# A change to a kernel

A Trainium2 kernel in raw Bass. Each change is traced through the code before it is run; then its result is given, and at the end why.

## The inputs

From the reference program:

~~~python
D_MODEL = 1024
BATCH = 1
SEQ = 256
DEPTH = 2
CTX_LEN = 256
GRID_W = 64
RET_HEADS = 4
RET_DK = 128
RET_DV = 128
RET_W = RET_HEADS * RET_DV
RET_CHUNK = 128
NA_HEADS = 8
NA_DH = 64
NA_W = NA_HEADS * NA_DH
NA_WIN_ROWS = 8
NA_WIN_COLS = 16
NA_ROW_BLOCK = 8
GQA_HEADS = 8
GQA_KV_HEADS = 2
GQA_DH = 64
GQA_W = GQA_HEADS * GQA_DH
GQA_KV_W = GQA_KV_HEADS * GQA_DH
Q_BLOCK = 128
ROPE_THETA = 10000.0
EPS = 1e-6
N_BRANCH = 3
IN_SPLITS = (RET_W, RET_W, RET_W, RET_W, NA_W, NA_W, NA_W, NA_W, GQA_W, GQA_KV_W, GQA_KV_W, GQA_W, N_BRANCH * D_MODEL)
IN_COLS = 4 * RET_W + 4 * NA_W + 2 * GQA_W + 2 * GQA_KV_W + N_BRANCH * D_MODEL
N_MIXERS = 2
N_A = (DEPTH + 1) // 2
N_B = DEPTH // 2
D_FF = 2816
LRU_WIDTH = D_MODEL
LRU_HEADS = 16
LRU_HEAD_DIM = LRU_WIDTH // LRU_HEADS
LRU_C = 8.0
CONV_WIDTH = 4
SG_WIDTH = D_MODEL
SG_HEADS = 8
SG_HEAD_DIM = SG_WIDTH // SG_HEADS
CHUNK = 128
NORM_EPS = 1e-6
_drawn_inputs = setup_inputs
def setup_inputs(seed=0):
    out = dict(first_inputs(seed))
    for name, value in second_inputs(seed + 1).items():
        if name != "x":
            out[name + "_2"] = value
    return out
def setup_inputs(seed=0):
    import zlib
    import numpy as np
    out = dict(_drawn_inputs(seed))
    spreads = {}
    factors = {'norm_w': 2.894,
     'ret_gn_w': 5.487,
     'na_rpb': 8.0,
     'q_norm_w': 8.0,
     'k_norm_w': 8.0,
     'rec_gate_a_b_2': 60.81,
     'rec_gate_x_b_2': 32.919,
     'sg_v_norm_2': 3.601}
    for name, (base, spread) in spreads.items():
        noise = np.random.default_rng([zlib.crc32(name.encode()), seed]).standard_normal(out[name].shape)
        drawn = base * np.exp(spread * noise) if base else spread * noise
        out[name] = jnp.asarray(drawn.astype(out[name].dtype))
    for name, factor in factors.items():
        out[name] = (out[name] * factor).astype(out[name].dtype)
    return out
~~~

## The kernel

This version passes the check below. Parts that the changes do not touch are left out, as marked.

~~~python
from contextlib import ExitStack
import numpy as np
import concourse.bass as bass
from concourse import mybir
F32 = mybir.dt.float32
F32R = mybir.dt.float32r
ALU = mybir.AluOpType
ACT = mybir.ActivationFunctionType
AX_X = mybir.AxisListType.X
P = 128
D = 1024
KC = D // P
SEQ = 256
BOTH = 2 * SEQ
DEPTH = 2
GRID_W = 64
# ... lines 17 to 21 left out
RAW = 6
# ... lines 23 to 25 left out
IN_AT = dict(zip(
    "rq rk rv rg nq nk nv ng gq gk gv gg mg".split(),
# ... lines 28 to 41 stand in the diff
            found = [tile] + ada[:count]
            del ada[:count]
# ... lines 44 to 67 stand in the diff
                out += [("ffn_g", layer, f, i), ("ffn_u", layer, f, i)]
            out += [("ffn_o", layer, f, r) for r in range(FC)]
# ... lines 70 to 75 left out
TILES = tile_order()
NT = len(TILES)
SPLIT_TILES = [t for t, tile in enumerate(TILES) if tile[0] != "ada"]
# ... lines 79 to 98 left out
        elif kind in ("gq", "gg"):
            out[t] = column_tile(a["w_in"][layer], IN_AT[kind] + GQA_COLS[n])
        elif kind in IN_AT:
# ... lines 102 to 104 left out
        elif kind in ("w_na_o", "w_ret_o"):
# ... lines 106 to 108 left out
        elif kind in ("ffn_g", "ffn_u"):
# ... lines 110 to 131 left out
PARAMS = [("c", 8), ("c_ctx", 8), ("ada_b", 48), ("norm_w", 16), ("ret_gn_w", 8), ("q_norm_w", 2), ("k_norm_w", 2),
# ... lines 133 to 135 left out
PARAM_AT = dict(zip([n for n, _ in PARAMS], np.cumsum([0] + [w for _, w in PARAMS]).tolist()))
# ... lines 137 to 180 left out
class Step:
    def __init__(self, kind, n, rows=None, m_spread=None, spread=None, chunks=None, first=None, last=None,
                 units=None, how=None, add_n=None, at=None, b=None, base=None, before=None, bias=None, blocks=None,
                 bn_at=None, br=None, branch=None, c=None, cols=None, dc=None, evac=None, f=None,
                 first_half=None, g=None, gate=None, h=None, half_n=None, hp=None, j=None, job=None, k=None,
                 key_at=None, keys=None, layer=None, live=None, m=None, m_n=None, mixer=None, norm=None,
                 o_use=None, outs=None, part=None, s_use=None, slot=None, src=None, t=None,
                 t_use=None, t_uses=None, tile=None, turn=None, u=None, up=None, what=None, out=None):
        self.kind, self.n = kind, n
        self.rows, self.m_spread, self.spread = rows, m_spread, spread
        self.chunks, self.first, self.last, self.units, self.how = chunks, first, last, units, how
        self.add_n, self.at, self.b, self.base = add_n, at, b, base
        self.before, self.bias, self.blocks, self.bn_at = before, bias, blocks, bn_at
        self.br, self.branch, self.c, self.cols = br, branch, c, cols
        self.dc, self.evac, self.f, self.first_half = dc, evac, f, first_half
        self.g, self.gate, self.h, self.half_n = g, gate, h, half_n
        self.hp, self.j, self.job, self.k = hp, j, job, k
        self.key_at, self.keys, self.layer, self.live = key_at, keys, layer, live
        self.m, self.m_n, self.mixer, self.norm = m, m_n, mixer, norm
        self.o_use, self.outs, self.part, self.s_use = o_use, outs, part, s_use
        self.slot, self.src, self.t = slot, src, t
        self.t_use, self.t_uses, self.tile, self.turn = t_use, t_uses, tile, turn
        self.u, self.up, self.what, self.out = u, up, what, out
class Schedule:
    def __init__(self):
        self.steps = []
# ... lines 207 to 211 left out
        self.hold = True
        self.half = 0
# ... lines 214 to 220 stand in the diff
        n = self.counts.get(kind, 0)
        self.counts[kind] = n + 1
        return n
    def use(self, bank):
        n = self.uses.get(bank, 0)
        self.uses[bank] = n + 1
        return n
    def add(self, kind, **fields):
        step = Step(kind=kind, n=self.count(kind), **fields)
        self.steps.append(step)
        return step
# ... lines 232 to 237 left out
    def flush(self):
        self.steps += self.lagged
        self.lagged = []
    def split_ahead(self, t):
        if self.hold:
            return
        done = t - sum(tile[0] == "ada" for tile in TILES[:t])
        while self.split_n < min(NS, done + self.ahead + 1):
            n = SPLIT_TILES[self.split_n]
            since = sum(tile[0] != "ada" for tile in TILES[max(n - RAW + 1, 0):t])
            if n >= RAW and not since and self.split_n > done:
                break
            self.add("split", t=n)
            self.split_n += 1
    def fill(self, slots=1):
        for _ in range(slots):
# ... lines 254 to 260 left out
    def later(self, parts, add_step):
        self.due.append([parts, add_step])
# ... lines 263 to 300 left out
    def close_pair(self):
# ... lines 302 to 304 left out
        self.split_ahead(self.tile - 1)
# ... lines 306 to 311 stand in the diff
                   first_half=first_half, half_n=self.count("half") if first_half else None, **fields)
        base = 0 if blocks == KC else 4 * self.half
# ... lines 314 to 319 stand in the diff
        for part in (parts if blocks == KC else (2, 2)):
            self.add("product", job=job, at=at, part=part, base=base)
            at += part
# ... lines 323 to 332 stand in the diff
    groups = []
    first = {"h": h_norm}
    def src():
        return dict(src="h", norm=first.pop("h", None))
    def proj(what, n):
        return s.product(what, n=n, **src())
    def key(name, g, job=None):
        g.k_job = s_add_evac(job or proj(name, BOTH), "key", g)
    def value(name, g, job=None, wait=2, bank="M"):
        job = job or proj(name, BOTH)
        g.v_evac = s.add_after_split("value_rows", job=job, g=g)
        def turn():
            use = s.use(bank)
            g.v_turn = s.add("value_turn", evac=g.v_evac, g=g, m=use if bank == "M" else None,
                             t_use=use if bank == "T" else None)
        s.later(wait, turn)
# ... lines 349 to 353 left out
        job = proj(name, live)
# ... lines 355 to 362 left out
    def softmax_units(g):
# ... lines 364 to 391 left out
        after = dict(zip(units, units[1:] + [None]))
# ... lines 393 to 402 left out
        slots = [lambda: scores(units[0]), rest, lambda: s.add("scale_probs", u=units[0])]
# ... lines 404 to 416 left out
    def retention_units(g):
        def slot(j):
            def run():
# ... lines 420 to 438 left out
    for c in range(4):
        g = new_group("na", c)
        g.bias = s.bias.pop(c) if c in s.bias else s.add("bias", layer=layer, c=c)
# ... lines 442 to 451 left out
        if layer == 0 and c == 0:
# ... lines 453 to 477 stand in the diff
    def merge(branch, q, last_out):
        br = ("na", "ret", "gqa").index(branch)
        mg = []
# ... lines 481 to 488 stand in the diff
            job = s.product(f"w_{branch}_o", n=live, src=f"o_{branch}", blocks=4, norm=None, parts=None,
                            outs=last_out)
            st = s.add("merge", job=job, dc=dc, br=br, gate=mg[i], cols=live,
                       add_n=s.count("add") if br else None, m_n=s.count("m") if br == 2 else None)
            merged["mg"][dc % 2] = st
    na = [g for g in groups if g.branch == "na"]
# ... lines 495 to 499 left out
    def norm_job(name, g, what, n):
        job = proj(name, n)
# ... lines 502 to 506 left out
        def spread(st):
            st.spread = s.add("head_spread", norm=st, g=g, what=what, cols=n, m=s.use("M"))
            s.later(1, lambda: rotate(st))
        def rotate(st):
            rot = s.add("rotate", norm=st, g=g, what=what, m=s.use("M"))
            if what == "key":
                g.k_rot = rot
            else:
# ... lines 515 to 532 stand in the diff
        s.background = [rest] * (5 if layer else 3) * (c == 0) + softmax_units(g)
        if c == 3:
            merge("ret", 3, ret[-1])
    gqa = [g for g in groups if g.branch == "gqa"]
# ... lines 537 to 543 left out
    if layer:
# ... lines 545 to 547 left out
        for dc in range(KC):
# ... lines 549 to 553 left out
            if dc >= 3:
                norm_part(s, norm, dc - 3)
        return norm
    norm = new_norm(s, live)
    for dc in range(KC):
        job = s.product("w_out", n=live, src="m", norm=None)
        up = s.add("gated_residual", job=job, dc=dc, layer=layer, cols=live)
# ... lines 561 to 582 stand in the diff
    if norm.part is None:
        norm.m, norm.part = s.use("M"), 0
    s.add("norm_part", norm=norm, at=i)
def norm_mean(s, norm):
# ... lines 587 to 593 left out
def square(s, norm, k, chunks, up, after_split=False):
    add = s.add_after_split if after_split else s.add
# ... lines 596 to 600 left out
    st = add("square", norm=norm, k=k, blocks=chunks, up=up, first=i == 0, last=last, slot=i % 2,
             before=norm.units[i - 2] if i >= 3 and not on_pe else None, outs=None,
             add_n=s.count("sq_add") if summed else None)
# ... lines 604 to 620 left out
    st = s.add("normed", norm=norm, k=k, h=s.count("h") if split else None)
    if split:
        st.how = shift_by(norm, k)
        st.at = s.count("shift_" + st.how)
# ... lines 625 to 637 left out
    norm.how, norm.layer = "ada", 0
# ... lines 639 to 680 left out
    for layer in range(DEPTH):
# ... lines 682 to 693 left out
    for layer in range(DEPTH):
# ... lines 695 to 710 left out
    ffn = s.add("ffn", t=s.tile, norm=norm, job=s.uses["G"], s_use=s.uses["S"])
    s.tile += 2 * FC
    s.split_n += 2 * FC + 1
    after = new_norm(s, SEQ, how, weight, adds)
# ... lines 715 to 745 left out
        job = s.product("rec_r", n=SEQ, src="h", norm=None, bank="S" if n == 3 else "G")
# ... lines 747 to 750 left out
        job = s.product("rec_y", n=SEQ, src="h", norm=None)
# ... lines 752 to 754 left out
        for _ in range(3):
# ... lines 756 to 842 left out
    after = new_norm(s, SEQ, "h", weight, "dve")
# ... lines 844 to 865 left out
        job = s.product("sg_v", n=SEQ, src="h", norm=None, bank="S" if n == 3 else "G")
        s.add("sg_v", job=job, c=n, norm=norm)
        up = s.add_after_split("sg_gelu", c=n)
        square(s, vnorm, n, 1, up, after_split=True)
# ... lines 870 to 872 left out
        job = s.product("sg_u", n=SEQ, src="h", norm=None)
# ... lines 874 to 894 left out
def block_kernel(nc, weights, first, params, consts, tokens, rpb, gate_a, gate_x, spatial, spatial_b, out):
    schedule = build_schedule()
    steps = schedule.steps
    ctx = ExitStack()
    with ctx:
        def sb(name, shape, dt=F32, stack=None):
            return (stack or ctx).enter_context(nc.sbuf_tensor(name, shape, dt))
        def sem(name):
            return ctx.enter_context(nc.semaphore(name))
# ... lines 904 to 906 left out
        raw = sb("raw", [P, RAW, D], stack=ring)
# ... lines 908 to 914 left out
        c_silu = sb("c_silu", [P, KC, 32])
        ada = sb("ada", [P, DEPTH, 24, 2])
# ... lines 917 to 926 left out
        square = sb("square", [P, 2, BOTH])
# ... lines 928 to 936 left out
        def hb(name, shape, dt=F32, stack=None):
            return sb(name, shape, dt, stack or hybrid)
# ... lines 939 to 944 left out
        bias = hb("bias", [P, 2, 2, 6 * GRID_W])
# ... lines 946 to 964 left out
        m_hi = hb("m_hi", [P, KC, BOTH], F32R, attention)
        m_lo = hb("m_lo", [P, KC, BOTH], F32R, attention)
        attention.close()
        early = hb("early", [P, 10, D], stack=attention)
        attention.close()
        hb("reserved", [P, 8 * BOTH + 4 * BOTH + 2 * BOTH + BOTH + 4 * BOTH + 12 * P])
# ... lines 971 to 982 stand in the diff
        mean_var = hb("mean_var", [P, 4, 2])
        ret_rs = hb("ret_rs", [P, 4])
        hybrid.close()
        branch_sum = square
# ... lines 987 to 1014 left out
        bank = [ctx.enter_context(nc.psum_tensor(f"bank{i}", [P, 512], F32)) for i in range(8)]
        G, S, T, O, M = bank[0:2], bank[2:4], bank[4:6], bank[6], bank[7]
        raw_landed = [sem(f"raw_landed{i}") for i in range(RAW)]
        g_free = [sem("g_free0"), sem("g_free1")]
        s_free = [sem("s_free0"), sem("s_free1")]
        t_free = [sem("t_free0"), sem("t_free1")]
# ... lines 1021 to 1023 left out
        tile_used = sem("tile_used")
        half_used = sem("half_used")
        s_full = sem("s_full")
        t_full = sem("t_full")
# ... lines 1028 to 1036 left out
        tok_landed = [sem(f"tok_landed{i}") for i in range(4)]
        c_zero = sem("c_zero")
# ... lines 1039 to 1044 stand in the diff
        prescaled = sem("prescaled")
        shifted = sem("shifted")
        set_up_dve = sem("set_up_dve")
        set_up_act = sem("set_up_act")
# ... lines 1049 to 1055 left out
        h_lo_ready = sem("h_lo_ready")
# ... lines 1057 to 1186 left out
        Q_SCALE = {"na": DH ** -0.5, "ret": 1.0}
        K_SCALE = {"na": 1.0, "ret": float(np.float32(P) ** np.float32(-0.5))}
        DECAY = 3 * P
        out_bank = [M, T[0], T[1], O]
        s_jobs = [st.job for st in steps if st.kind == "product" and st.at == 0 and st.job.s_use is not None]
# ... lines 1192 to 1198 stand in the diff
            for i in (0, 1, 3):
                sp.dma_start(x[:, 2 * i:2 * i + 2, :], tokens[:, 2 * i:2 * i + 2, :]).then_inc(tok_landed[i], 16)
            for k in range(KC):
                for c in range(2):
                    sp.dma_start(first_tiles[2 * k + c], first[2 * k + c, :, :]).then_inc(first_landed[k], 16)
                if k == 0:
                    for t in range(2):
                        sp.dma_start(raw[:, t, :], weights[t, :, :]).then_inc(raw_landed[t], 16)
            for t in range(2, RAW):
                sp.dma_start(raw[:, t, :], weights[t, :, :]).then_inc(raw_landed[t], 16)
            sp.dma_start(con[:, EARLY:], consts[:, EARLY:]).then_inc(tab_landed, 16)
            full = NT // RAW
            with sp.Fori(0, full - 1) as r:
                for i in range(RAW):
                    sp.wait_ge(tile_used, r * RAW + (i + 1))
                    sp.dma_start(raw[:, i, :], weights[r * RAW + (RAW + i), :, :]).then_inc(raw_landed[i], 16)
            for t in range(full * RAW, NT):
                sp.wait_ge(tile_used, t - RAW + 1)
                sp.dma_start(raw[:, t % RAW, :], weights[t, :, :]).then_inc(raw_landed[t % RAW], 16)
# ... lines 1218 to 1220 left out
            sp.wait_ge(cols_stored, 16 * KC // 2)
        @block.gpsimd
# ... lines 1223 to 1228 stand in the diff
            def bias_step(st):
                slot = st.c % 2
                if reader[slot] is not None:
# ... lines 1232 to 1239 stand in the diff
                if st.n == 0:
                    pool.wait_ge(h_lo_ready, KC)
# ... lines 1242 to 1247 stand in the diff
                fwd, bwd, cross, cross_b = (decay_s[:, i, :] for i in range(4))
                pool.affine_select(out=fwd, in_=fwd, compare_op=ALU.is_ge, fill=0.0, base=-P,
# ... lines 1250 to 1255 left out
            def ret_out_step(st):
# ... lines 1257 to 1260 left out
            def rotate_step(st):
# ... lines 1262 to 1264 left out
            def merge_step(st):
# ... lines 1266 to 1269 left out
                pool.tensor_tensor(v, v, branch_sum[:, st.dc % 2, 0:st.cols], ALU.add).then_inc(added, 1)
# ... lines 1271 to 1274 left out
            def norm_mean_step(st):
                pool.wait_ge(set_up_pool, 2)
                row_rstd_of(st.norm.m, st.norm.cols // P)
            def head_norm_step(st):
                row_rstd_of(st.m, 2 * st.cols // P)
            def square_step(st):
# ... lines 1281 to 1287 left out
            def ffn_step(st):
# ... lines 1289 to 1292 left out
                def scale(i, r=None):
# ... lines 1294 to 1310 left out
            def mixer_parameters(st):
                if st.n % 2:
                    return
                pool.wait_ge(h_lo_ready, st.norm.chunks[KC - 1].h + 1)
# ... lines 1315 to 1322 left out
                else:
# ... lines 1324 to 1330 stand in the diff
                if st.kind == "scores" and st.u.bias:
                    reader[st.u.g.c % 2] = 2 * st.u.bias_n + 1
                if st.kind in run:
                    run[st.kind](st)
        @block.scalar
        def _(act):
# ... lines 1337 to 1341 left out
            nc.scalar.activation(c_silu[:, :, 0], P_("c"), ACT.Silu).then_inc(set_up_act, 1)
            nc.scalar.activation(c_silu[:, :, 1], P_("c_ctx"), ACT.Silu).then_inc(set_up_act, 1)
# ... lines 1344 to 1346 left out
            def split(t):
                if t >= NT:
                    return
                act.wait_ge(raw_landed[t % RAW], 16 * (t // RAW + 1))
                n = SPLIT_NO[t]
# ... lines 1352 to 1357 stand in the diff
                act.wait_ge(set_up_act, 4)
                nc.scalar.activation(lam[:, 1, :], lam[:, 0, :], ACT.Exp, scale=-1.0).then_inc(set_up_act, 1)
                act.wait_ge(set_up_act, 5)
                act.wait_ge(set_up_dve, 1)
                nc.scalar.activation(lam[:, 0, :], lam[:, 1, :], ACT.Ln, bias=lam[:, 2, 0:1]).then_inc(set_up_act, 1)
            def square_step(st):
# ... lines 1364 to 1381 left out
            def normed_step(st):
# ... lines 1383 to 1387 left out
                if norm.layer:
                    act.wait_ge(ada_set, sections[1, 0])
                for j in range(2):
                    at = slice(SEQ * j, SEQ * j + SEQ)
                    ins = nc.scalar.activation((m if st.how == "act" else h_hi)[:, k, at], m[:, k, at], ACT.Identity,
                                               bias=ada[:, norm.layer, k, j:j + 1],
                                               scale=1.0 if st.how == "mult" else ada_a[:, k, j:j + 1])
# ... lines 1395 to 1399 left out
                nc.scalar.activation(h_hi[:, k, :], m[:, k, :], ACT.Copy).then_inc(h_hi_ready, 1)
            def evacuate_step(st):
                g, n = st.g, st.job.cols
                act.wait_ge(*complete(st.job))
                dst = g_buf(g, "q" if st.what == "query" else "k")
                scale = (Q_SCALE if st.what == "query" else K_SCALE)[g.branch]
                nc.scalar.activation(dst[:, 0, 0:n], G[st.job.n % 2][:, 0:n], ACT.Copy, scale=scale)\
                    .then_inc(qk_hi, 1)
            def rotate_step(st):
                dst, n = g_buf(st.g, "k" if st.what == "key" else "q"), st.norm.cols
                act.wait_ge(rot_sum, st.n + 1)
                nc.scalar.activation(dst[:, 0, 0:n], head_out[:, st.n % 2, 0:n], ACT.Copy).then_inc(rot_hi, 1)
# ... lines 1412 to 1516 left out
            def conv_step_act(st):
# ... lines 1518 to 1521 left out
                nc.scalar.activation(r_conv[:, c, :], r_pad[:, c, 0:SEQ], ACT.Identity, bias=par[:, b:b + 1],
                                     scale=par[:, at:at + 1]).then_inc(conv_tap, 1)
# ... lines 1524 to 1532 left out
            def rec_root_step(st):
                act.wait_ge(root_in, st.c + 1)
                v = th[:, 2 * st.c:2 * st.c + 2, :]
                nc.scalar.activation(v, v, ACT.Sqrt, scale=-1.0).then_inc(root_out, 1)
# ... lines 1537 to 1541 left out
            def rec_high_step(st):
                act.wait_ge(mix_ready, st.c + 1)
                nc.scalar.activation(mix_hi[:, 2 * st.c:2 * st.c + 2, :], mix_t[:, :, :], ACT.Copy).then_inc(mix_hi_ready, 1)
            def mix_split(c, n):
                act.wait_ge(mix_ready, n + 1)
                nc.scalar.activation(mix_hi[:, c, :], mix_t[:, n % 2, :], ACT.Copy).then_inc(mix_hi_ready, 1)
# ... lines 1548 to 1555 left out
            def sg_turn_step(st):
                act.wait_ge(t_full, st.t_use + 1)
                nc.scalar.activation(sg_vt[:, st.c % 2, :], T[st.t_use % 2][:, 0:SEQ], ACT.Copy)\
                    .then_inc(t_free[st.t_use % 2], 1)
            def sg_mix_step(st):
                mix_split(st.c, KC // 2 + st.n)
            run = {"split": split_step, "square": square_step, "set_up": set_up_step, "split_high": split_step,
# ... lines 1563 to 1569 stand in the diff
            for st in steps:
                if st.kind in run:
                    run[st.kind](st)
        @block.vector
        def _(dve):
# ... lines 1575 to 1581 left out
            def set_up_rest_step(st):
                if st.at == 0:
                    dve.wait_ge(set_up_act, 3)
# ... lines 1585 to 1591 left out
                dve.wait_ge(set_up_act, 6)
# ... lines 1593 to 1617 left out
            def ada_pair_step(st):
# ... lines 1619 to 1626 left out
                dve.tensor_copy(pair_rows(k), T[k % 2][:, 0:SEQ]).then_inc(pair_copied, 1)
            def ada_pair_turn_step(st):
                k = st.k
                dve.wait_ge(pair_turned, k + 1)
                if k:
                    dve.wait_ge(ada_set, k)
                else:
                    dve.wait_ge(par_landed, 16)
                at, nw = PARAM_AT["ada_b"], PARAM_AT["norm_w"] + k
                b = par[:, at:at + 2 * KC].rearrange("p (c k) -> p c k", c=2)[:, :, k].unsqueeze(2).to_broadcast([P, 2, 2])
                dst = ada[:, 0, 0:2 * KC, :].rearrange("p (c k) j -> p c k j", c=2)[:, :, k, :]
                dve.tensor_tensor(dst, T[k % 2][:, SEQ:SEQ + 4].rearrange("p (c j) -> p c j", c=2), b, ALU.add)\
                    .then_inc(ada_set, 1)
                dve.wait_ge(ada_set, k + 1)
# ... lines 1641 to 1656 stand in the diff
                dve.wait_ge(ada_set, sections[st.layer, 1])
                for j in range(2):
                    dve.scalar_tensor_tensor(out=ada_a[:, :, j], in0=ada[:, st.layer, KC:2 * KC, j], scalar=1.0,
                                             in1=par[:, at:at + KC], op0=ALU.add, op1=ALU.mult).then_inc(a_ready, 1)
            def norm_mean_step(st):
# ... lines 1662 to 1703 left out
            def split_x_step(st):
# ... lines 1705 to 1707 left out
                dve.scalar_tensor_tensor(out=h_low[:, k, :], in0=x[:, k, 0:SEQ], scalar=norm_weight(st.norm, k),
                                         in1=h_hi[:, k, 0:SEQ].bitcast(F32), op0=ALU.mult, op1=ALU.subtract)\
                    .then_inc(h_lo_ready, 1)
# ... lines 1711 to 2041 left out
            def spatial_weights_step(st):
                for i in range(2):
                    dve.wait_ge(t_full, st.t_uses[i] + 1)
                    dve.tensor_copy(ws_t[:, 4 * i:4 * i + 4, :],
                                    T[st.t_uses[i] % 2][:, :].rearrange("p (h d) -> p h d", h=4))\
                        .then_inc(t_free[st.t_uses[i] % 2], 1)
            def sg_mix_step(st):
# ... lines 2049 to 2059 left out
                dve.wait_ge(u_ready, c + 1)
                dve.tensor_tensor(mix_t[:, c % 2, :], mix_t[:, c % 2, :], sg_u[:, c, :], ALU.mult)\
# ... lines 2062 to 2068 stand in the diff
                   "fold_weights": fold_weights_step,
                   "evacuate": evacuate_step, "scores": scores_step,
                   "scale_probs": scale_probs_step, "turn_out": turn_out_step, "turn_low": turn_low_step, "ret_scores": ret_scores_step,
                   "ret_out": ret_out_step, "ret_norm": ret_norm_step, "head_norm": head_norm_step,
                   "head_spread": head_spread_step, "rotate": rotate_step, "ffn": ffn_step,
# ... lines 2074 to 2080 left out
        def _(pe):
# ... lines 2082 to 2088 left out
            def high_half(bank, t, j, both, start, stop):
                at = slice(P * j, P * j + P)
                return nc.tensor.matmul(bank[:, :], w_hi[:, SPLIT_NO[t] % SPLIT, at], both, start=start, stop=stop,
                                        skip_group_check=True)
            def low_half(bank, t, j, hi, stop):
                at = slice(P * j, P * j + P)
                return nc.tensor.matmul(bank[:, 0:SEQ], w_lo[:, t % RAW, at], hi, start=False, stop=stop,
                                        skip_group_check=True)
            def product_step(st):
                job = st.job
                n = job.cols
                dst = bank_of(job)[:, 0:n]
# ... lines 2101 to 2109 left out
                for i in range(st.at, st.at + st.part):
                    if job.src == "h":
                        if job.norm:
                            pe.wait_ge(h_lo_ready, job.norm.chunks[i].h + 1)
# ... lines 2114 to 2118 left out
                            pe.wait_ge(m_lo_ready, m_waited[0])
                        hi, lo = m_hi[:, i, 0:n], m_lo[:, i, 0:n]
# ... lines 2121 to 2129 stand in the diff
                        pe.wait_ge(set_up_busy, 1)
                    ones = w_hi[:, SPLIT - 1, 0:BOTH]
                    for _ in range(st.part):
                        nc.tensor.matmul(G[0][:, :], ones[:, 0:P], ones, start=True, stop=True)
                    return
# ... lines 2135 to 2154 stand in the diff
                    pe.wait_ge(set_up_act, 2)
                pe.wait_ge(first_landed[k], 32)
                if k >= 2:
                    pe.wait_ge(ada_set, k - 1)
# ... lines 2159 to 2164 left out
            def ada_pair_turn_step(st):
# ... lines 2166 to 2176 left out
            def norm_mean_step(st):
# ... lines 2178 to 2182 left out
            def sums(norm, u, start, stop):
                c = norm.cols
                if norm.add_n == "fold":
                    for b in range(c // P):
                        ins = nc.tensor.matmul(M[:, 2 * b:2 * b + 2], square_of(u)[:, P * b:P * b + P],
                                               fold_cols[:, u.k, :], start=start and b == 0, stop=stop,
                                               skip_group_check=True)
# ... lines 2190 to 2196 left out
            def norm_part_step(st):
# ... lines 2198 to 2407 left out
            def row_block(tile, c, dcs):
                for dc in dcs:
                    dst = out_bank[dc // 2][:, SEQ * (dc % 2):SEQ * (dc % 2) + SEQ]
# ... lines 2411 to 2415 left out
            def row_down_step(st):
# ... lines 2417 to 2419 left out
                if st.last:
                    ins.then_inc(tile_used, 1)
            def row_last_step(st):
# ... lines 2423 to 2428 left out
                for dc in (0, 2):
                    row_block(b, KC - 1, (dc, dc + 1)).then_inc(bank_full, 1)
                row_block(a, KC - 2, (4, 5))
                row_block(b, KC - 1, (4, 5)).then_inc(bank_full, 1)
                row_block(a, KC - 2, (6, 7)).then_inc(tile_used, 1)
                row_block(b, KC - 1, (6, 7)).then_inc(tile_used, 1)
            def spatial_weights_step(st):
                pe.wait_ge(ws_cut, 1)
                pe.wait_ge(down_added, 3 * KC)
                for i in range(2):
                    u = st.t_uses[i]
                    pe.wait_ge(t_free[u % 2], u // 2)
                    for h in range(4):
                        ins = nc.tensor.transpose(T[u % 2][:, P * h:P * h + P], ws[:, 4 * i + h, :], ident)
                    ins.then_inc(t_full, 1)
            def sg_turn_step(st):
                pe.wait_ge(v_normed, st.c + 1)
                pe.wait_ge(t_free[st.t_use % 2], st.t_use // 2)
# ... lines 2447 to 2449 left out
                ins.then_inc(t_full, 1)
            def sg_mix_step(st):
                pe.wait_ge(*t_out(st.turn.t_use))
                pe.wait_ge(s_free[st.s_use % 2], st.s_use // 2)
                for b in range(2):
# ... lines 2455 to 2461 stand in the diff
                   "head_spread": head_spread_step, "rotate": rotate_step, "ffn": ffn_step, "down": down_step, "rec_gates": rec_gates_step,
                   "row_down": row_down_step, "row_last": row_last_step, "spatial_weights": spatial_weights_step, "sg_turn": sg_turn_step, "sg_mix": sg_mix_step}
            for st in steps:
                if st.kind in run:
                    run[st.kind](st)
def kernel(**inputs):
# ... lines 2468 to 2484 left out
    args = [nc.dram_tensor(f"in_{n}", v.shape, F32, kind="ExternalInput").ap() for n, v in arrays.items()]
    args.append(nc.dram_tensor("out", (P, KC, SEQ), F32, kind="ExternalOutput").ap())
# ... lines 2487 to 2489 left out
~~~

## The check

Each version is built for the chip and then run in the instruction-level simulator with its race detector on. The run must end, and the outputs must be finite and agree with the reference within bounds. A version can fail by a data race, a semaphore race, a deadlock, NaN or inf, wrong values, a read of memory that it has not written, or a refusal by the build. The simulator fills memory that was never written with NaN and refuses most reads of bytes that still belong to an earlier tile.

## Change 1, to the kernel above

~~~diff
--- before.py
+++ after.py
@@ -28,14 +28,14 @@
     np.cumsum([0, 512, 512, 512, 512, 512, 512, 512, 512, 512, 128, 128, 512]).tolist(),
 ))
 GQA_COLS = [np.r_[DH * c:DH * c + DH, DH * (c + 4):DH * (c + 4) + DH] for c in range(4)]
-ADA_BESIDE = [(0, 2), (1, 0), (1, 1)]
-ADA_LAST = (1, 2)
-ADA_SLOTS = [0] * 4 + [2, 0] * 12
+ADA = [(0, 2), (1, 0), (1, 1), (1, 2)]
+ADA_SLOTS = [0] * 4 + [2, 1, 1, 1, 1, 1, 1] * 4
+ADA_CTX = 3
 REC_TILES = [(kind, n) for kind in ("rec_r", "rec_y", "rec_o") for n in range(KC)]
 def tile_order():
     out = []
     for layer in range(DEPTH):
-        ada = [("ada", *section, k) for section in ADA_BESIDE for k in range(KC)] if layer == 0 else []
+        ada = [("ada", *section, k) for section in ADA for k in range(KC)] if layer == 0 else []
         slots = list(ADA_SLOTS) if layer == 0 else [0] * len(ADA_SLOTS)
         def beside(tile):
             count = slots.pop(0)
@@ -44,24 +44,21 @@
             return found
         for c in range(4):
             for n, name in enumerate(("nk", "nv", "nq", "ng")):
-                out.append((name, layer, c))
+                out += beside((name, layer, c))
         for h in range(4):
             for n, name in enumerate(("rk", "rv", "rq", "rg")):
                 out += beside((name, layer, h))
         for q in range(4):
-            out += beside(("mg", layer, KC + 2 * q)) + beside(("mg", layer, KC + 2 * q + 1))
-            out.append(("w_na_o", layer, q))
-        out += beside(("gk", layer, 0)) + beside(("gv", layer, 0))
+            out += [("mg", layer, KC + 2 * q), ("mg", layer, KC + 2 * q + 1), ("w_na_o", layer, q)]
+        out += [("gk", layer, 0), ("gv", layer, 0)]
         for c in range(4):
-            out += beside(("gq", layer, c)) + beside(("gg", layer, c)) if c == 0 else [("gq", layer, c), ("gg", layer, c)]
+            out += [("gq", layer, c), ("gg", layer, c)]
             for q in {0: [], 1: [0], 2: [1], 3: [2, 3]}[c]:
                 out += [("mg", layer, 2 * q), ("mg", layer, 2 * q + 1), ("w_ret_o", layer, q)]
         for q in range(4):
             out += [("mg", layer, 2 * KC + 2 * q), ("mg", layer, 2 * KC + 2 * q + 1), ("w_gqa_o", layer, q)]
         for n in range(KC):
             out.append(("w_out", layer, n))
-            if layer == 0 and n % 2:
-                out += [("ada", *ADA_LAST, k) for k in (n - 1, n)]
     for layer in range(DEPTH):
         for f in (0, 1):
             for i in range(FC):
@@ -214,7 +211,6 @@
         self.background = []
         self.due = []
         self.lagged = []
-        self.section = None
         self.bias = {}
         self.bn = 0
     def count(self, kind):
@@ -306,6 +302,9 @@
     def product(self, what, src, n, blocks=KC, parts=(3, 3, 2), bank="G", **fields):
         kind = TILES[self.tile][0]
         assert kind == what, (kind, what, self.tile)
+        beside = []
+        while blocks == KC and self.tile + len(beside) + 1 < NT and TILES[self.tile + len(beside) + 1][0] == "ada":
+            beside.append(self.tile + len(beside) + 1)
         first_half = blocks < KC and self.half == 0
         job = Step(kind="job", n=self.use("G") if bank == "G" else None,
                    s_use=self.use("S") if bank == "S" else None, tile=self.tile, src=src, cols=n, blocks=blocks, what=what,
@@ -314,6 +313,7 @@
         if base == 0:
             self.split_ahead(self.tile)
         self.flush()
+        job.u = [self.ada_sum(t) for t in beside]
         at = 0
         if self.hold:
             parts = (2, 3, 3)
@@ -323,10 +323,19 @@
             self.part_done()
             self.fill()
         if blocks == KC:
-            self.tile += 1
+            self.tile += 1 + len(beside)
         else:
             self.tile, self.half = self.tile + self.half, 1 - self.half
+        for st in job.u:
+            if st.k == KC - 1:
+                self.later(3, lambda st=st: self.ada_fold(st.c))
         return job
+    def ada_sum(self, t):
+        _, layer, c, k = TILES[t]
+        return self.add("ada_sum", tile=t, c=ADA.index((layer, c)), k=k)
+    def ada_fold(self, section):
+        u = self.add("ada_fold", c=section, t_use=self.use("T"))
+        self.later(1, lambda: self.add("ada_turn", u=u, layer=ADA[section][0], c=ADA[section][1]))
 def schedule_layer(s, layer, h_norm, first_jobs=None):
     live = BOTH if layer == 0 else SEQ
     blocks = live // P
@@ -453,25 +462,14 @@
             s.add("set_up")
         s.drain()
         s.background = softmax_units(g)
-    ada = [(section, k) for section in ADA_BESIDE for k in range(KC)] if layer == 0 else []
-    slots = list(ADA_SLOTS) if ada else [0] * len(ADA_SLOTS)
-    def ada_tiles():
-        count = slots.pop(0)
-        for section, k in ada[:count]:
-            ada_tile(s, section, k)
-        del ada[:count]
     for h in range(4):
         g = new_group("ret", h)
         if h == 0:
             g.decay = s.add("decay", g=g)
         key("rk", g)
-        ada_tiles()
         value("rv", g)
-        ada_tiles()
         query("rq", g)
-        ada_tiles()
         gate("rg", g)
-        ada_tiles()
         s.drain()
         s.background = retention_units(g)
     merged = {"mg": [None, None]}
@@ -481,8 +479,6 @@
         for dc in (2 * q, 2 * q + 1):
             job = proj("mg", live)
             mg.append(s.add_after_split("merge_gate", job=job, slot=dc % 2, before=merged["mg"][dc % 2], cols=live))
-            if branch == "na":
-                ada_tiles()
         if branch == "gqa":
             s.drain()
         for i, dc in enumerate((2 * q, 2 * q + 1)):
@@ -515,18 +511,12 @@
                 g.q_rot = rot
         s.later(2 if not layer or what == "query" and g.c == 0 else 1 if what == "key" else 3, norm)
     norm_job("gk", kv, "key", BOTH)
-    ada_tiles()
     value("gv", kv, wait=2 if layer else 3, bank="T" if layer else "M")
-    ada_tiles()
     for c in range(4):
         g = new_group("gqa", c)
         g.kv = kv
         norm_job("gq", g, "query", live)
-        if c == 0:
-            ada_tiles()
         gate("gg", g)
-        if c == 0:
-            ada_tiles()
         for q in {0: [], 1: [0], 2: [1], 3: [2]}[c]:
             merge("ret", q, ret[-1])
         s.drain()
@@ -561,22 +551,7 @@
         square(s, norm, dc, 1, up, after_split=True)
         if dc == KC - 1:
             norm_part(s, norm, 0)
-        if layer == 0 and dc % 2:
-            for k in (dc - 1, dc):
-                ada_tile(s, ADA_LAST, k)
     return norm
-def ada_tile(s, section, k):
-    if k == 0:
-        s.section = Step("section", s.count("section"), layer=section[0], c=section[1], t_use=s.use("T"))
-    s.flush()
-    if section != ADA_LAST or k < KC - 2:
-        s.split_ahead(s.tile)
-    s.add("ada_tile", tile=s.tile, u=s.section, k=k)
-    s.tile += 1
-    if k == KC - 1:
-        done = s.section
-        done.tile = s.tile - 1
-        s.later(1, lambda: s.add("ada_turn", u=done))
 def new_norm(s, cols, how=None, weight=None, adds="pool"):
     return Step("norm", s.count("norm"), cols=cols, how=how, layer=weight, units=[], chunks=[], add_n=adds)
 def norm_part(s, norm, i):
@@ -971,12 +946,11 @@
         first_tiles = [early[:, i, :] for i in range(10)]
         half_tanh, head_sq = scaled[:, 0, :], scaled[:, 1, :]
         merge_tanh = hb("merge_tanh", [P, 2, BOTH])
-        turned_m = merge_tanh[:, 0, 0:SEQ]
-        turned_b = bias[:, 0, 0, 0:SEQ]
         work = hb("work", [P, 4, BOTH])
         probs, probs_t = work[:, 0:2, :], work[:, 2:4, :]
         first_tiles += [early_o[:, i, :] for i in range(4)]
         first_tiles += [work[:, 2 * i:2 * i + 2, :].rearrange("p a b -> p (a b)") for i in range(2)]
+        pick = hb("pick", [P, 64])
         abs_dif = hb("abs_dif", [P, 3 * P])
         row_stat = hb("row_stat", [P, 3, 4])
         bn = hb("bn", [P, 4, 6])
@@ -1039,6 +1013,11 @@
         strip_set = sem("strip_set")
         pair_full = sem("pair_full")
         pair_copied = sem("pair_copied")
+        pick_set = sem("pick_set")
+        ada_x = sem("ada_x")
+        ada_ctx = sem("ada_ctx")
+        ada_added = sem("ada_added")
+        ada_summed = sem("ada_summed")
         pair_turned = sem("pair_turned")
         ada_set = sem("ada_set")
         set_up_busy = sem("set_up_busy")
@@ -1192,7 +1171,14 @@
         r_jobs = [st.job for st in steps if st.kind == "conv_in"]
         y_jobs = [st.job for st in steps if st.kind == "rec_y"]
         v_jobs = [st.job for st in steps if st.kind == "sg_v"]
-        sections = {(st.u.layer, st.u.c): KC + st.n + 1 for st in steps if st.kind == "ada_turn"}
+        sections = {(st.layer, st.c): KC + st.n + 1 for st in steps if st.kind == "ada_turn"}
+        def ada_sums(section, cond):
+            at = 4 * (section % 2) + 2 * cond
+            return m[:, at:at + 2, :].rearrange("p a b -> p (a b)")
+        def ada_product(st):
+            return (merge_tanh, branch_sum)[ctx_adds(st) % 2][:, :, :].rearrange("p a b -> p (a b)")
+        def ctx_adds(st):
+            return (KC - 1) * st.c + st.k - 1
         block = ctx.enter_context(nc.Block())
         @block.sync
         def _(sp):
@@ -1223,6 +1209,9 @@
         def _(pool):
             pool.memset(w_hi[:, SPLIT - 1, 0:BOTH].bitcast(F32), 1.0).then_inc(set_up_busy, 1)
             pool.memset(c_silu[:, :, :], 0.0).then_inc(c_zero, 1)
+            pool.memset(pick[:, :], 0.0).then_inc(pick_set, 1)
+            pool.wait_ge(pick_set, 1)
+            pool.memset(pick[:, 31:32], 1.0).then_inc(pick_set, 1)
             pool.memset(eps[:, :], EPS).then_inc(set_up_pool, 1)
             pool.memset(neg_half[:, :], -0.5).then_inc(set_up_pool, 1)
             reader = [None, None]
@@ -1232,8 +1221,6 @@
                     pool.wait_ge(biased, reader[slot] + 1)
                 if st.n == 0:
                     pool.wait_ge(first_landed[KC - 1], 32)
-                if st.layer and st.c < 2:
-                    pool.wait_ge(ada_set, sections[1, 1])
                 pool.dma_start(bias[:, slot, :, :], rpb[st.layer, st.c]).then_inc(bias_landed[slot], 16)
                 pool.wait_ge(tab_landed, 16)
                 pool.wait_ge(bias_landed[slot], 16 * (st.n // 2 + 1))
@@ -1242,6 +1229,14 @@
                 b = bias[:, slot, :, :].rearrange("p h (r c) -> p (h r) c", r=6)
                 window = C_("window").unsqueeze(1).to_broadcast([P, 12, GRID_W])
                 pool.tensor_tensor(b, b, window, ALU.add).then_inc(bias_ready, 1)
+            def ada_sum_step(st):
+                if st.c >= ADA_CTX or st.k == 0:
+                    return
+                pool.wait_ge(ada_ctx, st.n + 1)
+                if ctx_adds(st):
+                    pool.wait_ge(ada_added, ctx_adds(st))
+                v = ada_sums(st.c, 1)
+                pool.tensor_tensor(v, v, ada_product(st), ALU.add).then_inc(ada_added, 1)
             def decay_step(st):
                 n = st.n
                 pool.wait_ge(decay_exp, 4 * n + 4)
@@ -1324,7 +1319,7 @@
                     pool.dma_start(ws[:, :, :], spatial.rearrange("h p q -> p h q")).then_inc(mix_landed, 16)
                     rows = spatial_b.rearrange("h p -> (h p)").partition_broadcast(P)
                     pool.dma_start(ws_b[:, :, :].rearrange("p h q -> p (h q)"), rows).then_inc(mix_landed, 16)
-            run = {"square": square_step, "norm_mean": norm_mean_step, "head_norm": head_norm_step, "bias": bias_step, "decay": decay_step, "ret_out": ret_out_step,
+            run = {"square": square_step, "norm_mean": norm_mean_step, "head_norm": head_norm_step, "bias": bias_step, "ada_sum": ada_sum_step, "decay": decay_step, "ret_out": ret_out_step,
                    "rotate": rotate_step, "merge": merge_step,
                    "ffn": ffn_step}
             for st in steps:
@@ -1352,6 +1347,19 @@
                 if n >= SPLIT:
                     act.wait_ge(tile_used, SPLIT_TILES[n - SPLIT] + 1)
                 nc.scalar.activation(w_hi[:, n % SPLIT, :], raw[:, t % RAW, :], ACT.Copy).then_inc(hi_ready, 1)
+            def ada_sum_step(st):
+                if st.c >= ADA_CTX:
+                    return
+                if st.n == 0:
+                    act.wait_ge(h_lo_ready, KC)
+                    act.wait_ge(set_up_act, 2)
+                if st.k == 0 and st.c >= 2:
+                    act.wait_ge(ada_summed, st.c - 1)
+                if st.k and ctx_adds(st) >= 2:
+                    act.wait_ge(ada_added, ctx_adds(st) - 1)
+                act.wait_ge(raw_landed[st.tile % RAW], 16 * (st.tile // RAW + 1))
+                dst = ada_product(st) if st.k else ada_sums(st.c, 1)
+                nc.scalar.activation(dst, raw[:, st.tile % RAW, :], ACT.Copy, scale=c_silu[:, st.k, 1:2]).then_inc(ada_ctx, 1)
             def set_up_step(st):
                 nc.scalar.activation(log_g[:, 0, :], P_("decay"), ACT.Exp).then_inc(set_up_act, 1)
                 nc.scalar.activation(lam[:, 0, :], P_("rec_lambda"), ACT.Abs).then_inc(set_up_act, 1)
@@ -1563,7 +1571,7 @@
                    "normed": normed_step, "weigh": weigh_step, "evacuate": evacuate_step, "value_rows": value_rows_step,
                    "gate": gate_step, "merge_gate": merge_gate_step, "merge": merge_step, "scores": scores_step,
                    "turn_probs": turn_probs_step, "turn_high": turn_high_step, "decay": decay_step,
-                   "head_evacuate": head_evacuate_step, "rotate": rotate_step, "ffn": ffn_step,
+                   "ada_sum": ada_sum_step, "head_evacuate": head_evacuate_step, "rotate": rotate_step, "ffn": ffn_step,
                    "rec_gates": rec_gates_step, "split_x": split_x_step, "rec_decay": rec_decay_step, "rec_square": rec_square_step, "rec_root": rec_root_step,
                    "conv": conv_step_act, "rec_gelu": rec_gelu_step, "rec_high": rec_high_step, "sg_gelu": sg_gelu_step, "sg_u_gelu": sg_u_gelu_step, "sg_turn": sg_turn_step,
                    "sg_mix": sg_mix_step}
@@ -1641,16 +1649,30 @@
                 dve.scalar_tensor_tensor(out=ada_a[:, k, :], in0=ada[:, 0, KC + k, :], scalar=1.0,
                                          in1=par[:, nw:nw + 1].to_broadcast([P, 2]), op0=ALU.add, op1=ALU.mult)\
                     .then_inc(a_ready, 1)
+            def ada_sum_step(st):
+                c = c_silu[:, st.k, 0:1]
+                tile, v = raw[:, st.tile % RAW, :], ada_sums(st.c, 0)
+                if st.n == 0:
+                    dve.wait_ge(h_lo_ready, KC)
+                    dve.wait_ge(set_up_act, 2)
+                if st.k == 0 and st.c >= 2:
+                    dve.wait_ge(ada_set, KC + st.c - 1)
+                dve.wait_ge(raw_landed[st.tile % RAW], 16 * (st.tile // RAW + 1))
+                if st.k == 0:
+                    dve.tensor_scalar(v, tile, c, None, ALU.mult).then_inc(ada_x, 1)
+                    return
+                dve.wait_ge(ada_x, st.n)
+                dve.scalar_tensor_tensor(out=v, in0=tile, scalar=c, in1=v, op0=ALU.mult, op1=ALU.add).then_inc(ada_x, 1)
             def ada_turn_step(st):
                 u = st.u
-                at = PARAM_AT["ada_b"] + 24 * u.layer + KC * u.c
-                dve.wait_ge(tile_used, u.tile + 1)
+                at = PARAM_AT["ada_b"] + 24 * st.layer + KC * st.c
+                dve.wait_ge(ada_summed, u.n + 1)
                 dve.wait_ge(ada_set, KC + st.n)
-                turned = turned_m if (u.layer, u.c) == ADA_LAST else turned_b
+                turned = ada_sums(u.c, 0)[:, 0:SEQ]
                 dve.transpose(turned, T[u.t_use % 2][:, 0:SEQ]).then_inc(t_free[u.t_use % 2], 1)
                 dve.wait_ge(*t_out(u.t_use))
                 b = par[:, at:at + KC].unsqueeze(2).to_broadcast([P, KC, 2])
-                dve.tensor_tensor(ada[:, u.layer, KC * u.c:KC * u.c + KC, :],
+                dve.tensor_tensor(ada[:, st.layer, KC * st.c:KC * st.c + KC, :],
                                   turned.rearrange("p (k q) -> p k q", k=KC)[:, :, 0:2], b, ALU.add).then_inc(ada_set, 1)
             def ada_scale_step(st):
                 at = PARAM_AT["norm_w"] + KC * st.layer
@@ -2062,7 +2084,7 @@
                     .then_inc(mix_ready, 1)
                 mix_low(c, KC // 2 + st.n)
             run = {"split": lambda st: split(st.t), "split_low": lambda st: split(st.t), "add_square": add_square_step, "set_up_rest": set_up_rest_step, "prescale": prescale_step,
-                   "ada_pair": ada_pair_step, "ada_pair_turn": ada_pair_turn_step, "ada_turn": ada_turn_step, "ada_scale": ada_scale_step, "norm_mean": norm_mean_step,
+                   "ada_pair": ada_pair_step, "ada_pair_turn": ada_pair_turn_step, "ada_sum": ada_sum_step, "ada_turn": ada_turn_step, "ada_scale": ada_scale_step, "norm_mean": norm_mean_step,
                    "norm_spread": norm_spread_step, "normed": normed_step, "result": result_step, "value_turn": value_turn_step,
                    "split_x": split_x_step, "rec_y": rec_y_step, "sg_v": sg_v_step, "sg_u": sg_u_step,
                    "bank_residual": bank_residual_step, "down_residual": down_residual_step, "gate": gate_step, "merge": merge_step, "gated_residual": gated_residual_step,
@@ -2121,9 +2143,12 @@
                     else:
                         o = o_of(job.src[2:])
                         hi, lo = o_hi[o][:, i, 0:n], o_lo[o][:, i, 0:n]
+                    if i == KC - 1 and job.u:
+                        pe.wait_ge(ada_x, job.u[-1].n + 1)
+                        pe.wait_ge(ada_ctx, min(job.u[-1].n + 1, ADA_CTX * KC))
                     ins = three(dst, (job.tile, st.base + i), hi, lo, start=(i == 0), stop=(i == job.blocks - 1))
                 if st.at + st.part == job.blocks:
-                    ins.then_inc(half_used if job.first_half else tile_used, 1)
+                    ins.then_inc(half_used if job.first_half else tile_used, 1 + len(job.u or []))
             def busy_step(st):
                 if st.job is None:
                     if st.n == 0:
@@ -2135,20 +2160,23 @@
                 pe.wait_ge(g_free[st.job % 2], st.job // 2)
                 for _ in range(st.part):
                     nc.tensor.matmul(G[st.job % 2][:, 0:P], ident, ident, start=True, stop=True)
-            def ada_tile_step(st):
-                u, k = st.u, st.k
-                if k == 0:
-                    pe.wait_ge(set_up_act, 2)
-                    if u.t_use >= 2:
-                        pe.wait_ge(t_free[u.t_use % 2], u.t_use // 2)
-                pe.wait_ge(raw_landed[st.tile % RAW], 16 * (st.tile // RAW + 1))
-                columns = raw[:, st.tile % RAW, :].rearrange("p (k g q) -> p g k q", k=KC, g=4)
-                for g in range(4):
-                    ins = nc.tensor.matmul(T[u.t_use % 2][32 * g:32 * g + 32, 0:SEQ], c_silu[:, k, :], columns[:, g, :, :],
-                                           start=(k == 0), stop=(k == KC - 1), skip_group_check=True)
-                    if g == 0 and k == KC - 1:
-                        ins.then_inc(t_full, 1)
-                ins.then_inc(tile_used, 1)
+            def ada_fold_step(st):
+                conds = 2 if st.c < ADA_CTX else 1
+                pe.wait_ge(pick_set, 2)
+                pe.wait_ge(ada_x, KC * (st.c + 1))
+                if conds == 2:
+                    pe.wait_ge(ada_added, (KC - 1) * (st.c + 1))
+                if st.t_use >= 2:
+                    pe.wait_ge(t_free[st.t_use % 2], st.t_use // 2)
+                for j in range(conds):
+                    columns = ada_sums(st.c, j).rearrange("p (k g q) -> p g k q", k=KC, g=4)
+                    for g in range(4):
+                        ins = nc.tensor.matmul(T[st.t_use % 2][32 * g:32 * g + 32, 0:SEQ], pick[:, 31 - j:63 - j],
+                                               columns[:, g, :, :], start=(j == 0), stop=(j == conds - 1),
+                                               skip_group_check=True)
+                        if g == 0 and j == conds - 1:
+                            ins.then_inc(t_full, 1)
+                ins.then_inc(ada_summed, 1)
             def ada_pair_step(st):
                 k = st.k
                 if k == 0:
@@ -2455,7 +2483,7 @@
                     ins = nc.tensor.matmul(S[st.s_use % 2][:, P * b:P * b + P], sg_vt[:, st.c % 2, P * b:P * b + P],
                                            ws_t[:, st.c, :], start=True, stop=True)
                 ins.then_inc(s_full, 1)
-            run = {"product": product_step, "busy": busy_step, "ada_pair": ada_pair_step, "ada_pair_turn": ada_pair_turn_step, "ada_tile": ada_tile_step, "norm_part": norm_part_step, "norm_mean": norm_mean_step,
+            run = {"product": product_step, "busy": busy_step, "ada_pair": ada_pair_step, "ada_pair_turn": ada_pair_turn_step, "ada_fold": ada_fold_step, "norm_part": norm_part_step, "norm_mean": norm_mean_step,
                    "norm_spread": norm_spread_step, "value_turn": value_turn_step, "scores": scores_step,
                    "turn_probs": turn_probs_step, "values": values_step, "turn_out": turn_out_step,
                    "ret_scores": ret_scores_step, "ret_out": ret_out_step, "head_norm": head_norm_step,
~~~

### Trace

1. Hunks in order.
 - Constants and `tile_order`: the 32 "ada" tiles move beside the na and ret projections.
 - `Schedule`: `section` goes. `product` finds `beside`, fills `job.u`, advances `tile` by `1 + len(beside)`. `ada_sum` and `ada_fold` are new.
 - `schedule_layer`: `ada_tiles` and `ada_tile` go.
 - SBUF: `turned_m` and `turned_b` go; `pick` [P, 64] arrives.
 - Semaphores `pick_set`, `ada_x`, `ada_ctx`, `ada_added`, `ada_summed` are new, with views of `m`, `merge_tanh` and `branch_sum` (the `square` buffer).
 - Pool: `pick` memsets, context adds; the bias wait on `ada_set` goes. ACT: context products. DVE: x sums, turn from `ada_summed`.
 - PE: extra waits and a larger `tile_used` increment in products; `ada_fold` into T.

2. Tile order. `ADA_SLOTS` has 4 + 28 = 32 entries, and 4·8 = 32 tiles. `beside` runs 16 times for na and 16 for ret, so the list empties exactly. The first four projections get none; ("nk",0,1) gets two, each of the next six one. Section 0 ends at ("nq",0,2), section 3 at ("rg",0,3). `product` advances past the same run, so `assert kind == what` stays satisfied. Layer 1 pops 32 zeros.

3. Are raw slots freed early? ACT and DVE read `raw[:, st.tile % RAW, :]`; SP reloads on `tile_used`. PE at `i == KC - 1` waits `ada_x >= job.u[-1].n + 1` and `ada_ctx >= min(n + 1, 24)`, then the last matmul adds `1 + len(job.u)`. First trip: sums n=0,1, so waits are 2 and 2, increment 3. Last: n=31, waits 32 and 24, increment 2. Section 3 has no ACT read, which matches the 24. Both readers precede the release.

4. Can those waits hang? The sums are added after `self.flush()` and before the product's parts, so ACT and DVE meet them behind earlier work only. Tile t+2 needs tile t−4 used, which belongs to an earlier product. In `split_ahead`, `since` requires a normal tile between n−RAW+1 and t, so the owner of tile n−RAW is an earlier product even when that tile is "ada". No cycle follows from loading.

5. The accumulators in `m`. Section 0 uses chunks 0–1 (x) and 2–3 (context), section 1 uses 4–7, sections 2 and 3 repeat. First trip: both writers wait `h_lo_ready >= KC`; the h_lo writes follow the reads of `m` for all eight chunks. At c=2, k=0 DVE waits `ada_set >= KC + 1` (turn 0 done), ACT waits `ada_summed >= 1` (fold 0 done). At c=3 DVE waits KC + 2. DVE k>0 waits `ada_x >= st.n`, so its read-modify-write is ordered by a semaphore; the Trainium skill's Vector engine page says that the DRAIN after an op does not make a same-engine read-after-write safe.

6. The context chain. ACT k=0 writes the sum directly; k=1..7 write a product numbered j = 7c + k − 1 into buffer j % 2. At j=2 ACT waits `ada_added >= 1`, the add that read j=0; at j=20 it waits 19, the add that read j=18. Pool waits `ada_ctx >= n + 1`, which covers k=0 as well, and `ada_added >= j`. Across j=6 to 7 Pool waits 7 and gets it. Total adds 21.

7. Could a product overwrite `square` or `merge_tanh` in other use? The norm's squares precede the normed chunks awaited in step 5. Afterwards `merge_gate` writes `merge_tanh` and merges write `branch_sum`. Fold 2 waits `ada_added >= 21` on PE; the ("mg") product comes after it, and the merge gate uses that product. PE matmuls complete in program order, so Pool's last reads precede those writes. Other users of `square` inside the left-out na/ret bodies are not visible.

8. The fold. `pick[:, 31]` is 1. For j=0 columns 31..62 put it at row 0; for j=1 columns 30..61 put it at row 1. Memset ordering uses `pick_set` 1, then 2. Each group g writes 32 partitions at 32g with `start=(j == 0)`; the Trainium skill's PSUM page states that clearing is per bank and written quadrant, so the four groups do not clear each other. The sum over k then over partitions equals the former eight-step accumulation. Section 3 folds only x; its row 1 is zero. Is that row needed? `ADA[3]` is (1, 2), the layer-1 gate, and layer 1 has live = SEQ, so only column 0 matters. The fold reads `ada_x >= 8(c+1)` and `ada_added >= 7(c+1)`: 8 and 7 first, 32 at last.

9. The turn. `t_full` fires on the last j's g=0, before g=1..3 finish. DVE instead waits `ada_summed >= u.n + 1`, set by the final matmul. `turned` overwrites the first 256 columns of the x sum, which PE has then finished reading; `t_out` orders the transpose before its own read. `ada_set` counts KC + n + 1 agree with `sections`. The removed bias wait guarded only `turned_b`, now gone.

10. Does a T bank stay held too long? Formerly a section held T over eight tiles; now the fold takes its use when added, and the turn follows through `later(1)`. Softmax units now run nearby during na and use T too. A background slot taking two T uses and making DVE wait on the second before the turn would stall. The slot bodies and `part_done` are left out, so nothing printed establishes that; the T hold is shorter but its neighbours changed.

11. Later writers of `m`. Section 3's fold comes three parts after the last ret gate tile, around the first mg products; of the merges only those for dc=4 write chunk 4, several products later, and PE order covers the fold's read. The turn is DVE work scheduled long before. Sections 0–2 are folded earlier still.

12. Operands. The ACT Copy takes a [P, 1] scale pointer, which ScalarE takes; DVE reads fp32 SBUF with a [P, 1] scalar; Pool touches SBUF only; PE output goes to PSUM. Views all have 1024 columns. `pick` adds 256 bytes per partition; the total cannot be formed.

13. Weighing. No visible fault was found. The riskiest new access is ACT's product write to the shared `merge_tanh`/`branch_sum` pair; `act.wait_ge(ada_added, ctx_adds(st) - 1)` closes reuse, and fold 2's wait on 21 closes the handover to the merges. The remaining doubt is a slot deadlock on T in the unprinted softmax slots. The forecast is that the version passes.

Verdict before the run: it passes the check (chance of passing: 73 in 100).

### Result

The version passed the check. It also gave the right result on a Trainium2 chip.

## Why change 1 passed

A near version deadlocked:

~~~text
DeadlockException: Deadlock detected!
simulate(): machine quiescent with 25 timeline(s) still parked — deadlock:
  core 0 I-177: parked on SemWait { wait: SyncWait { sync_type: semaphore, id: 146, ant_name: Some("ada_ctx"), wait_mode: sem_ge_imm, wait_value: Some(2), wait_reg: None }, receive_overhead_ns: 35 }
  core 0 I-20386: parked on SemWait { wait: SyncWait { sync_type: semaphore, id: 116, ant_name: Some("tile_used"), wait_mode: sem_ge_reg, wait_value: None, wait_reg: Some("SP_tmp_125") }, receive_overhead_ns: 0 }
[cut]
~~~

From that version to this one:

~~~diff
--- before.py
+++ after.py
@@ -1572,5 +1572,5 @@
                    "gate": gate_step, "merge_gate": merge_gate_step, "merge": merge_step, "scores": scores_step,
                    "turn_probs": turn_probs_step, "turn_high": turn_high_step, "decay": decay_step,
-                   "head_evacuate": head_evacuate_step, "rotate": rotate_step, "ffn": ffn_step,
+                   "ada_sum": ada_sum_step, "head_evacuate": head_evacuate_step, "rotate": rotate_step, "ffn": ffn_step,
                    "rec_gates": rec_gates_step, "split_x": split_x_step, "rec_decay": rec_decay_step, "rec_square": rec_square_step, "rec_root": rec_root_step,
                    "conv": conv_step_act, "rec_gelu": rec_gelu_step, "rec_high": rec_high_step, "sg_gelu": sg_gelu_step, "sg_u_gelu": sg_u_gelu_step, "sg_turn": sg_turn_step,
~~~

The rule that decides is in the code: a step kind reaches an engine only through `if st.kind in run`, so an unlisted kind is skipped without an error. All increments of `ada_ctx` come from the ACT `ada_sum_step`, and two engines wait on them: Pool with `pool.wait_ge(ada_ctx, st.n + 1)` and PE with `pe.wait_ge(ada_ctx, min(job.u[-1].n + 1, ADA_CTX * KC))`. The line that keeps this alive is `"ada_sum": ada_sum_step` in the ACT `run` table.

The near version lacks only that entry. The function is defined, yet `ada_ctx` stays 0. For the first product with two tiles beside it, `job.u[-1].n` is 1, so PE waits for 2; Pool's first add, n = 1, also waits for 2. The message shows I-177 parked on `ada_ctx` with value 2, and does not name its engine, so either wait fits. I-20386 is parked on `tile_used`: likely the SP reload loop, since PE never reaches its increment of `1 + len(job.u or [])`.

With the entry present, each of the 24 context tiles (sections 0 to 2) increments once. The largest wait is `min(32, 24)` = 24, so it is met. The simulator and a chip run both passed this version; no chip run of the near version is shown.

The trace in hindsight. The forecast was right. Steps 3 and 6 decided it: the counts 2 and 2 first, 32 and 24 last, and 21 context adds recount correctly. They took for granted that the ACT step is dispatched; no step looked at the `run` tables, the place the near version broke. Step 5's claim that the h_lo writes follow the reads of `m`, step 7's order of squares before normed chunks, and step 11's place for the merges' writes rest partly on left-out lines. Step 10's doubt about T slots rests on unprinted bodies; the simulator run settles that this schedule does not deadlock.

To carry over. When a change adds a step kind with its own semaphore on several engines, check that each engine's dispatch table lists the kind, and that the number of increments issued reaches the largest wait.
